# A change to a kernel

A Trainium2 kernel in raw Bass. Each change is traced through the code before it is run; then its result is given, and at the end why.

## The inputs

From the reference program:

~~~python
D_MODEL = 1024
BATCH = 1
SEQ = 2048
DEPTH = 1
CTX_LEN = 256
GRID_W = 64
EXPAND = 2
MIX_WIDTH = EXPAND * D_MODEL
HGRN_WIDTH = MIX_WIDTH // 2
FOURIER_WIDTH = MIX_WIDTH - HGRN_WIDTH
HGRN_HEAD_DIM = 128
HGRN_HEADS = HGRN_WIDTH // HGRN_HEAD_DIM
FOURIER_GROUPS = 4
FOURIER_GROUP_DIM = FOURIER_WIDTH // FOURIER_GROUPS
IN_WIDTH = 5 * HGRN_WIDTH + 2 * FOURIER_WIDTH
CHUNK = 32
POS_BASE = 10000.0
EPS = 1e-6
F_MIN = 1e-6
kernel_name = "hybrid_hgrn2_fnet_prefix"
F32 = jnp.float32
_drawn_inputs = setup_inputs
def setup_inputs(seed: int = 0) -> dict:
    key = jax.random.key(seed)
    ks = jax.random.split(key, 14)
    d = D_MODEL
    nrm = lambda k, s: jax.random.normal(k, s, dtype=F32)
    return {
        "x": nrm(ks[0], (BATCH, SEQ, d)),
        "c": nrm(ks[1], (BATCH, d)),
        "ctx": nrm(ks[2], (BATCH, CTX_LEN, d)),
        "c_ctx": nrm(ks[3], (d,)),
        "norm_w": 1.0 + 0.02 * nrm(ks[4], (DEPTH, d)),
        "w_ada": 0.5 * d ** -0.5 * nrm(ks[5], (DEPTH, d, 3 * d)),
        "b_ada": 0.01 * nrm(ks[6], (DEPTH, 3 * d)),
        "w_in": d ** -0.5 * nrm(ks[7], (DEPTH, d, IN_WIDTH)),
        "lower_bounds": 1.0 + 0.1 * nrm(ks[8], (2, DEPTH, HGRN_WIDTH)),
        "hgrn_norm_w": 1.0 + 0.02 * nrm(ks[9], (DEPTH, HGRN_WIDTH)),
        "w_fourier": FOURIER_GROUP_DIM ** -0.5 * nrm(ks[10], (DEPTH, FOURIER_GROUPS, FOURIER_GROUP_DIM, FOURIER_GROUP_DIM)),
        "b_fourier": 0.01 * nrm(ks[11], (DEPTH, FOURIER_WIDTH)),
        "w_out": MIX_WIDTH ** -0.5 * nrm(ks[12], (DEPTH, MIX_WIDTH, d)),
        "final_norm_w": 1.0 + 0.02 * nrm(ks[13], (d,)),
    }
def setup_inputs(seed=0):
    import zlib
    import numpy as np
    out = dict(_drawn_inputs(seed))
    spreads = {}
    factors = {'ctx': 51.148,
     'c_ctx': 64.0,
     'norm_w': 8.0,
     'b_ada': 8.0,
     'hgrn_norm_w': 27.864,
     'b_fourier': 51.017,
     'final_norm_w': 7.815}
    for name, (base, spread) in spreads.items():
        noise = np.random.default_rng([zlib.crc32(name.encode()), seed]).standard_normal(out[name].shape)
        drawn = base * np.exp(spread * noise) if base else spread * noise
        out[name] = __import__('jax').numpy.asarray(drawn.astype(out[name].dtype))
    for name, factor in factors.items():
        out[name] = (out[name] * factor).astype(out[name].dtype)
    return out
~~~

## The kernel

This version passes the check below. Parts that the changes do not touch are left out, as marked.

~~~python
from contextlib import ExitStack
from dataclasses import dataclass
import concourse.bass as bass
import numpy as np
from concourse import mybir
from concourse.alu_op_type import AluOpType as ALU
F32 = mybir.dt.float32
F32R = mybir.dt.float32r
U8 = mybir.dt.uint8
ACT = mybir.ActivationFunctionType
AX = mybir.AxisListType
P = 128
D = 1024
SEQ = 2048
CTX = 256
GRID_W = 64
KT = D // P
HEADS = 8
# ... lines 19 to 25 left out
NG = SEQ // GRP
# ... lines 27 to 31 left out
def mm3(nc, out, st_hi, st_lo, mv_hi, mv_lo, start, stop):
    nc.tensor.matmul(out, st_hi, mv_hi, start=start, stop=False)
    nc.tensor.matmul(out, st_hi, mv_lo, start=False, stop=False)
    return nc.tensor.matmul(out, st_lo, mv_hi, start=False, stop=stop)
def mm3_by_columns(nc, out, st_hi, st_lo, mv_hi, mv_lo, stop):
    n = out.shape[-1]
    for st, mv in ((st_hi, mv_hi), (st_hi, mv_lo), (st_lo, mv_hi)):
        for cols in (slice(0, n // 2), slice(n // 2, n)):
            last = nc.tensor.matmul(out[:, cols], st, mv[:, cols], start=False, stop=stop and st is st_lo and cols.stop == n)
    return last
# ... lines 42 to 46 left out
class Room:
# ... lines 48 to 53 left out
    def clear(self, pool, but=()):
# ... lines 55 to 60 left out
    def at(self, name, shape, offset, dt=F32):
        return self.nc.alloc_sbuf_tensor_at(f"{self.stage}_{name}", shape, dt, offset=offset)
    def slab(self, name, size):
        self.sb(name, [P, size], U8)
# ... lines 65 to 80 left out
W = 256
H_GROUP = KT * GRP * 4
N_BLOCKS = HG // W
KB = 1024
WORK = 78 * KB
HALF_LINE = 64
@dataclass
class Handover:
# ... lines 89 to 99 left out
    stored: list
# ... lines 101 to 107 left out
    all_stored: int
def front(nc, block, r, work, spare, bank, x_rows, ctx_rows, w_ada, w_in, conds, b_ada, b_ada_cols, norm_w_cols, bounds_cols, row_codes, col_code, masks_in,
          ident, masks, one_minus_lb, h_base, h_hi, h_lo, states, value_rows, tokens, waves_even, waves_odd, waves_mid, middle, middle_col, pair_stored, mid_here, pieces, gate_row):
    H = D // 2
    CT = CTX // P
    NB = N_BLOCKS
    HC = KT * CTX * 4
    VALUE_BLOCK = (0, 1, 5, 14)
    BLOCK_V3, BLOCK_F, BLOCK_Q = 6, 12, 13
    HOME = (0, 1, 0, 0, 0, 0, 1, 1, 1, 1, 1, 1, 0, 1, 0)
    def block_c(h):
        return 2 + h if h < 3 else 4 + h
    EVENS, ODDS = 3, 2
    EVEN_N, ODD_N = (HALF + 2) // EVENS, HALF // ODDS
    E_STEPS, STEPS = EVENS * KT, (EVENS + ODDS) * KT
    FILLS = [*((0, f) for f in range(KT + 1)), (1, KT), *((1, f) for f in range(KT)), (2, KT), (2, 0), (3, KT), *((2, f) for f in range(1, KT))]
    WAVE_FILL = len(FILLS)
    FIRST_FILL = WAVE_FILL + (EVENS + ODDS) * FG
    UNITS = 3 * NG
    LAST_FILL = FIRST_FILL + UNITS
    WAVE_STORE = 3 * KT
    FIRST_STORE = WAVE_STORE + (EVENS + ODDS) * FG
    LAST_STORE = FIRST_STORE + UNITS
    WAVE_BANKS = (0, 1, 2, 3, 5, 6, 7)
    def wave_bank(n_fill):
        return bank[WAVE_BANKS[(n_fill - WAVE_FILL) % len(WAVE_BANKS)]]
    def fill_of(n, f):
        return LAST_FILL + f if n == NB - 1 and f < KT else FILLS.index((n, f))
    def store_of(n, f):
        return LAST_STORE + f if n == NB - 1 else KT * n + f
# ... lines 138 to 144 stand in the diff
    lo = [r.at("lo0", [P, KT, W], work + 16384, F32R), r.at("lo1", [P, KT, W], work + 36864, F32R)]
    out = [r.at(f"out{i}", [P, 2, W], work + 24576 + 2048 * i) for i in range(2)]
    rows_sc = r.at("rows_sc", [P, GRP], work + 24576)
    stage0 = [r.at(f"stage{b}", [P, D], work + 28672 + 4096 * b) for b in range(4)]
    TMP = 3
    tmp = [r.at(f"tmp{i}", [P, GRP], work + 45056 + 2048 * i) for i in range(TMP)]
    col = r.at("col", [P, H], work + 51200)
    junk = r.at("junk", [P, D], work + 53248)
    v_ctx = r.at("v_ctx", [P, CT, HG], work + 45056)
    key = r.at("key", [P, 2, CTX], work + 53248)
    gate = r.at("gate", [P, 2, CTX], work + 55296)
    key_t = r.at("key_t", [P, 2, CT, P], work + 57344)
    state = r.at("state", [P, 2, P], work + 59392)
    little = work + 76 * KB
    w_raw = [r.at(f"w_raw{i}", [P, FG, 2 * P], at) for i, at in enumerate((spare, spare + 4 * KB, work + 60 * KB, work + 64 * KB))]
    w_fold, w_low = ([r.at(f"{n}{k}", [P, FG, P], work + (30 + 4 * k) * KB, dt) for k in range(KT)] for n, dt in (("w_fold", F32), ("w_low", F32R)))
    w_high = [r.at(f"w_high{k}", [P, FG, P], work + (28 + 4 * k) * KB, F32R) for k in range(KT)]
    w_odd = [r.at(f"w_odd{k}", [P, FG, P], work + 2 * k * KB) for k in range(KT)]
    w_mid = r.at("w_mid", [P, KT, 2 * FG], spare + 11712, F32R)
    even_at, odd_at = ([work + at * KB + HALF_LINE for at in places] for places in ((68, 72, 16, 20), (68, 72, 60, 64)))
    token_hi = [[r.at(f"token_hi{o}{i}", [P, GRP], at, F32R) for i, at in enumerate(places)] for o, places in enumerate((even_at, odd_at))]
    token_raw, token_lo = ([[r.at(f"{n}{o}{i}", [P, GRP], at + 2 * KB, dt) for i, at in enumerate(places)]
                            for o, places in enumerate((even_at, odd_at))] for n, dt in (("token_raw", F32), ("token_lo", F32R)))
    here = [r.at(f"here{i}", [P, GRP], spare + 2 * KB * i) for i in range(2)]
    both = [r.at(f"both{i}", [P, GRP], spare + (4 + 2 * i) * KB) for i in range(2)]
    there = r.at("there", [P, GRP + 1], spare + 8 * KB)
    mid_out = r.at("mid_out", [2 * FG, EVEN_N], spare + 10304)
    mid_rows = r.at("mid_rows", [FG, HALF + 2], spare)
# ... lines 173 to 180 left out
    stage_c = [r.at(f"stage_c{b}", [P, D], hc_base + HC + 4096 * b) for b in range(CT)]
    row0 = [r.at(f"row0{b}", [P, H], h_base + 2048 * b) for b in range(4)]
    row2 = [r.at(f"row2{b}", [P, H], hc_base + 2048 * b) for b in range(4)]
# ... lines 184 to 203 left out
    stored = [r.sem(f"stored{i}") for i in range(2)]
# ... lines 205 to 234 left out
    def slot(s):
# ... lines 236 to 273 left out
    def _(sp):
# ... lines 275 to 307 left out
        def load_tokens(s):
# ... lines 309 to 314 left out
            sp.dma_start(slot(s)[1][:, 0:n], tokens[odd][k * P:(k + 1) * P, at:at + n]).then_inc(token_here[s % 4], DMA)
# ... lines 316 to 374 left out
    def _(v):
# ... lines 376 to 384 left out
        def split_rows(g):
            for k in range(KT):
                e = g * KT + k
                v.wait_ge(modulated, e + 1)
                nc.vector.tensor_copy(h_hi[g][:, k, :], tmp[e % TMP][:]).then_inc(split_hi, 1)
                v.wait_ge(split_hi, e + 1)
                nc.vector.tensor_tensor(h_lo[g][:, k, :], tmp[e % TMP][:], h_hi[g][:, k, :].bitcast(F32),
# ... lines 392 to 401 left out
        def split_block(p, landed, size=W):
            b = HOME[p]
            v.wait_ge(w_here, landed * DMA)
            nc.vector.tensor_copy(hi[b][:, :, 0:size], raw[:, :, 0:size]).then_inc(hi_done, 1)
            v.wait_ge(hi_done, p + 1)
            nc.vector.tensor_tensor(lo[b][:, :, 0:size], raw[:, :, 0:size], hi[b][:, :, 0:size].bitcast(F32),
                                    ALU.subtract).then_inc(lo_done, 1)
        def weigh(h):
# ... lines 410 to 412 left out
            for d in range(2):
                last = nc.vector.tensor_scalar(key[:, d, :], key[:, d, :], one_minus_lb[:, d, h:h + 1], None, ALU.mult)
# ... lines 415 to 430 left out
        def pair_tokens(i):
# ... lines 432 to 434 left out
            nc.vector.tensor_tensor(here[b][:], h_hi[g][:, k, :].bitcast(F32), h_lo[g][:, k, :].bitcast(F32), ALU.add)
            if g:
                nc.vector.tensor_tensor(there[:, GRP:GRP + 1], h_hi[3][:, k, 0:1].bitcast(F32), h_lo[3][:, k, 0:1].bitcast(F32), ALU.add)
            nc.vector.tensor_tensor(there[:, 0:GRP], h_hi[3 - g][:, k, :].bitcast(F32), h_lo[3 - g][:, k, :].bitcast(F32),
# ... lines 439 to 467 left out
        def tokens_low(s):
            odd, j, k = step_of(s)
            high, whole, low = slot(s)
            n = loaded_columns(s)
            v.wait_ge(token_high_done, s + 1)
            if not odd and n < EVEN_N:
                nc.vector.tensor_copy(high[:, n:EVEN_N], h_hi[2][:, k, 0:EVEN_N - n])
                nc.vector.tensor_copy(low[:, n:EVEN_N], h_lo[2][:, k, 0:EVEN_N - n])
# ... lines 476 to 488 left out
        nc.vector.tensor_scalar(one_minus_lb[:], lb_inv[:], -1.0, 1.0, ALU.mult, ALU.add).then_inc(lb_done, 1)
# ... lines 490 to 589 left out
    def _(act):
# ... lines 591 to 617 left out
        def evacuate_rows(n, f):
# ... lines 619 to 621 left out
            wait_count(act, stored[o], n_store // 2 * DMA)
# ... lines 623 to 628 left out
            act.dma_start(token_rows[:, 2 * f:2 * f + 2, n * W:(n + 1) * W], out[o][:]).then_inc(stored[o], DMA)
# ... lines 630 to 641 left out
        def tokens_high(s):
            n = loaded_columns(s)
            act.wait_ge(token_here[s % 4], (s // 4 + 1) * DMA)
            nc.scalar.activation(slot(s)[0][:, 0:n], slot(s)[1][:, 0:n], ACT.Copy).then_inc(token_high_done, 1)
# ... lines 646 to 655 left out
        def evacuate_wave(turn, group):
# ... lines 657 to 659 left out
            n_fill, n_store = WAVE_FILL + FG * turn + group, WAVE_STORE + FG * turn + group
# ... lines 661 to 663 left out
            act.wait_ge(stored[o], n_store // 2 * DMA)
            nc.scalar.activation(flat, wave_bank(n_fill)[:, 0:size], ACT.Copy).then_inc(evacuated, 1)
            act.wait_ge(evacuated, n_fill + 1)
            act.dma_start(rows_out[group * P:(group + 1) * P, j * size:(j + 1) * size], flat).then_inc(stored[o], DMA)
        def evacuate_first(name, unit):
            n_fill, n_store = FIRST_FILL + unit, FIRST_STORE + unit
            o, group = n_store % 2, unit % NG
            act.wait_ge(product, n_fill + 1)
            act.wait_ge(stored[o], n_store // 2 * DMA)
# ... lines 673 to 675 left out
            act.dma_start(pieces[name][0:P, group * GRP:(group + 1) * GRP], flat).then_inc(stored[o], DMA)
# ... lines 677 to 699 left out
        act.dma_start(masks[:], masks_in).then_inc(masks_in_sem, DMA)
# ... lines 701 to 779 left out
        for group in range(FG):
            evacuate_wave(EVENS + ODDS - 1, group)
        for unit in range(NG):
            evacuate_first("key_f", unit)
        for unit in range(NG, 2 * NG):
            evacuate_first("key_b", unit)
            if unit == NG:
                mid_rows_high()
        for unit in range(2 * NG, 3 * NG):
            evacuate_first("query", unit)
# ... lines 790 to 792 left out
    def _(pe):
# ... lines 794 to 813 left out
        def rows_fill(n, f, p):
# ... lines 815 to 819 left out
            for u in range(2):
                t = 2 * f + u
                at = slice(t % TPG * P, (t % TPG + 1) * P) if f < KT else slice(u * P, (u + 1) * P)
                a_hi, a_lo = (h_hi[t // TPG], h_lo[t // TPG]) if f < KT else (hc_hi, hc_lo)
                for k in range(KT):
                    last = mm3(nc, bank[n_fill % 4][:, u * W:(u + 1) * W], a_hi[:, k, at], a_lo[:, k, at],
                               hi[b][:, k, :], lo[b][:, k, :], k == 0, k == KT - 1)
            last.then_inc(product, 1)
        def first_values(g):
# ... lines 829 to 832 left out
            for k in range(KT):
                pe.wait_ge(split_done, g * KT + k + 1)
                for f in (2 * g, 2 * g + 1):
                    for u in range(2):
                        at = slice((f % 2 * 2 + u) * P, (f % 2 * 2 + u + 1) * P)
                        last = mm3(nc, bank[f % 2 * 2 + u][:, 0:W], h_hi[g][:, k, at], h_lo[g][:, k, at],
                                   hi[b][:, k, :], lo[b][:, k, :], k == 0, k == KT - 1)
# ... lines 840 to 843 left out
        def context_forget(h):
# ... lines 845 to 848 left out
            for d in range(2):
                for k in range(KT):
                    last = mm3(nc, ps_z[:, d, :], hi[b][:, k, d * P:(d + 1) * P], lo[b][:, k, d * P:(d + 1) * P],
# ... lines 852 to 877 left out
        def first_unit(p, at, unit):
            b, n_fill, group = HOME[p], FIRST_FILL + unit, unit % NG
            if unit % NG == 0:
                pe.wait_ge(lo_done, p + 1)
            pe.wait_ge(evacuated, n_fill - 3)
            for k in range(KT):
                operands = (bank[n_fill % 4][:], hi[b][:, k, at:at + P], lo[b][:, k, at:at + P], h_hi[group][:, k, :], h_lo[group][:, k, :])
                if k and unit >= 2 * NG:
                    last = mm3_by_columns(nc, *operands, k == KT - 1)
                else:
                    last = mm3(nc, *operands, k == 0, k == KT - 1)
            last.then_inc(product, 1)
        def wave_step(s):
            odd, j, k = step_of(s)
            size = ODD_N if odd else EVEN_N
            high, whole, low = slot(s)
# ... lines 894 to 897 left out
            for group in range(FG):
                n_fill = WAVE_FILL + FG * turn + group
                if k == 0:
                    pe.wait_ge(evacuated, n_fill - (3 if turn == 0 else len(WAVE_BANKS) - 1))
                    if turn == 1 and group == 0:
                        pe.wait_ge(key_t_copied, HEADS)
                        pe.wait_ge(s_copied, HEADS)
                done = mm3(nc, wave_bank(n_fill)[:, 0:size], w_high[k][:, group, :], w_low[k][:, group, :], high[:, 0:size], low[:, 0:size],
                           k == 0, k == KT - 1)
                if k == KT - 1:
                    done.then_inc(product, 1)
            if not odd:
# ... lines 910 to 913 left out
                done = nc.tensor.matmul(ps_mid[0:FG, :], w_mid[:, k, 0:FG], low[:, 0:size], start=False, stop=k == KT - 1)
            if not odd or k < KT - 1:
                done.then_inc(step_done, 1)
# ... lines 917 to 981 left out
        for unit in range(NG):
            first_unit(BLOCK_F, 0, unit)
        residual_gate(0)
        for unit in range(NG, NG + 2):
            first_unit(BLOCK_F, P, unit)
        residual_gate(1)
        for unit in range(NG + 2, 2 * NG):
            first_unit(BLOCK_F, P, unit)
        for unit in range(2 * NG, 2 * NG + 3):
            first_unit(BLOCK_Q, 0, unit)
# ... lines 992 to 997 left out
    return Handover(z_done=z_done, sig_done=sig_done, key_t_copied=key_t_copied, s_done=s_done, s_copied=s_copied, s_out=s_out,
                    gate_row_done=gate_row_done, gate_added=gate_added, gate_out=gate_out, product=product, evacuated=evacuated,
                    stored=stored, masks_in=masks_in_sem, mid_here=mid_here, wave_fills=FIRST_FILL, first_fills=LAST_FILL, all_fills=LAST_FILL + KT,
                    keys_stored=(FIRST_STORE + 2 * NG) // 2 * DMA, queries_stored=(FIRST_STORE + UNITS) // 2 * DMA,
                    all_stored=(LAST_STORE + KT) // 2 * DMA)
BASE = 8
MID = BASE // 2
LEVELS = (BASE, 16, 32, 64)
MASKED = 3
def score_masks():
    s, t = np.arange(P)[:, None], np.arange(P)[None, :]
    masks = np.zeros((P, 2, MASKED, P), np.uint8)
    for d in range(2):
        a, b = (s, t) if d == 0 else (P - 1 - s, P - 1 - t)
        masks[:, d, 0] = (a // BASE == b // BASE) & (a <= b)
        masks[:, d, 1] = (b // BASE % 2 == 1) & (a // BASE == b // BASE - 1)
        masks[:, d, MASKED - 1] = a // 16 < b // 16
    return masks
@dataclass
class Leaving:
    product: list
    proj_done: object
    proj_copied: object
    proj_stored: list
    key_t_copied: list
    o_copied: list
    o_stored: list
    w_here: object
    all_products: int
    all_units: int
    units_of_head: int
    steps: int
    outputs: object
    rows_out: object
    chain: object
def heads(nc, block, r, front_room, work, spare, bank, handed, w_in, one_minus_lb, ident, masks, h_hi, h_lo, states, value_rows, scratch, o_rows):
    PROD, OPS, GATED, CHAIN, TOT = 8, 6, 7, 5, 5
    KEYS_T, INC, OUT = 6, 7, 8
    BANK_OF = (1, 2, 2, 2)
    PARTS = [slice(at, at + 32) for at in range(0, P, 32)]
    PIECE_SLOT = (0, 1, 0, 1, 0)
    PIECES_OF = [[(name, h + 1) for name in OF_NEXT] + [(name, h) for name in OF_THIS] for h in range(HEADS - 2)]
    PIECES_OF += [[(name, HEADS - 1) for name in OF_NEXT] + [("gate_f", HEADS - 2)],
                  [("gate_a", HEADS - 2)] + [(name, HEADS - 1) for name in OF_THIS]]
# ... lines 1042 to 1051 stand in the diff
    def tiles(n, offset):
        return r.at(n, [P, TPG, P], offset)
    raw = r.at("raw", [P, KT, P], HC)
    hi = [r.at(f"hi{b}", [P, KT, P], at, F32R) for b, at in enumerate((HC + 2 * row, GATE_W))]
    lo = [r.at(f"lo{b}", [P, KT, P], at, F32R) for b, at in enumerate((HC + 4 * row, GATE_W + 2 * row))]
    projected = [piece(f"projected{b}", at) for b, at in enumerate((QUERY_W, GATE_W + 6 * row))]
    query = [piece(f"query{d}", VALUES + (6 + d) * row) for d in range(2)]
    key = [piece(f"key{d}", HC + (6 + d) * row) for d in range(2)]
    PLANES_AT = (RAW, spare + 3 * row)
    two_planes = lambda n, offset: r.at(n, [P, 2, GRP], offset)
    query_planes = [two_planes(f"query_planes{d}", PLANES_AT[d] + d * row) for d in range(2)]
    key_planes = [two_planes(f"key_planes{d}", PLANES_AT[d] + (1 - d) * row) for d in range(2)]
    query_far = [query_planes[d][:, d, :] for d in range(2)]
    key_far = [key_planes[d][:, 1 - d, :] for d in range(2)]
    query_turned = [query_planes[d][:, 1 - d, :] for d in range(2)]
    key_turned = [key_planes[d][:, d, :] for d in range(2)]
    value = [[tiles(f"value{d}{b}", at + d * row) for b, at in enumerate((VALUES, GATE_W + 4 * row))] for d in range(2)]
    gate = [piece(f"gate{d}", VALUES + (2 + d) * row) for d in range(2)]
    inverse = [piece(f"inverse{d}", VALUES + (4 + d) * row) for d in range(2)]
    first_half = [piece(f"first_half{d}", QUERY_W + (1 + d) * row) for d in range(2)]
    key_t = [tiles(f"key_t{d}", QUERY_W + (3 + d) * row) for d in range(2)]
    state = [r.at(f"state{d}", [P, TPG + 1, P], QUERY_W + 5 * row + d * (TPG + 1) * P * 4) for d in range(2)]
    total = [r.at(f"total{d}", [P, 2 * GRP // BASE], QUERY_W + 15 * KB + d * KB // 2) for d in range(2)]
    near = [tiles(f"near{d}", at) for d, at in enumerate((GATE_W + 7 * row, LITTLE))]
    score = [tiles(f"score{g}", spare + g * row if g < NG - 1 else RAW + 3 * row) for g in range(NG)]
    o = [tiles(f"o{d}", OUT_ROWS + d * row) for d in range(2)]
    ps_proj = bank[4:6]
# ... lines 1079 to 1131 left out
        at = 2 * GRP // BASE - 2 * GRP // b
        return total[d][:, at:at + GRP // b]
    def halves_at(h, g, slot):
        return sum(map(len, SLOTS_OF[h][:g])) + SLOTS_OF[h][g].index(slot) if slot in SLOTS_OF[h][g] else None
# ... lines 1136 to 1139 left out
    def outputs(pe, h, g):
        n, b = NG * h + g, g % 2
        for d in range(2):
            wait_count(pe, copied[d], MASKED * n + MASKED)
            wait_count(pe, chained[d], CHAIN * n + TPG)
            for t in range(TPG):
# ... lines 1146 to 1148 left out
                done = nc.tensor.matmul(ps[d][2][:, t, :], tile(query_far[d], t), state[d][:, before, :], start=g < NG // 2, stop=True)
            done.then_inc(product[d], 1)
    def rows_out(act, h, g):
        n = NG * h + g
        for d in range(2):
            wait_count(act, product[d], PROD * n + OUT)
            wait_count(act, o_stored[d], n * DMA)
            if n == 0:
                for sem in handed.stored:
                    act.wait_ge(sem, handed.all_stored)
            nc.scalar.activation(o[d][:], ps[d][2][:], ACT.Copy).then_inc(o_copied[d], 1)
        for d in range(2):
            wait_count(act, o_copied[d], n + 1)
            t = group_of(d, g) * GRP
            act.dma_start(o_rows[d][t:t + GRP, bass.ds(h * P, P)].rearrange("(t p) n -> p t n", p=P),
                          o[d][:]).then_inc(o_stored[d], DMA)
    def chain(v, h, g):
        n = NG * h + g
        for j in range(TPG):
            for d in range(2):
                t = j if d == 0 else TPG - 1 - j
                wait_count(v, chained[d], CHAIN * n + j + 1)
                if j == 0:
                    wait_count(v, product[d], PROD * n + INC)
                    wait_count(v, totalled[d], TOT * n + TOT)
                nc.vector.scalar_tensor_tensor(state[d][:, j + 1, :], state[d][:, j, :], total_of(d, P)[:, j:j + 1],
                                               ps[d][1][:, t, :], ALU.mult, ALU.add).then_inc(chained[d], 1)
    @block.gpsimd
    def _(pool):
        def turn(h, first=0):
            for j, (name, head) in list(enumerate(PIECES_OF[h]))[first:]:
                wait_count(pool, lo_done, FIRST_PIECE[h] + j)
                pool.dma_start(raw[:], w_view[:, :, bass.ds(PIECES[name][0] + head * P, P)]).then_inc(w_here, DMA)
        pool.wait_ge(handed.product, handed.wave_fills)
        name, head = PIECES_OF[0][0]
        pool.dma_start(raw[:], w_view[:, :, bass.ds(PIECES[name][0] + head * P, P)]).then_inc(w_here, DMA)
        pool.wait_ge(handed.product, handed.first_fills)
        for d in range(2):
# ... lines 1187 to 1192 stand in the diff
        for h in range(1, HEADS - 1):
            turn(h)
            if h == 2:
                for d in range(2):
                    pool.wait_ge(product[d], PROD * NG * h)
                    pool.wait_ge(o_stored[d], NG * h * DMA)
                front_room.clear(pool)
        turn(HEADS - 1)
    @block.sync
    def _(sp):
        def start_state(h):
            for d in range(2):
                wait_count(sp, chained[d], CHAIN * NG * h)
                sp.dma_start(state[d][:, TPG, :], states[d][bass.ds(h * P, P), :]).then_inc(start_here[d], DMA)
        def load(h, g, parts=("key", "value", "query"), after=None):
            for d in range(2):
                t = group_of(d, g) * GRP
                if "key" in parts:
                    if after is not None:
                        wait_count(sp, product[d], PROD * after + 1)
                        wait_count(sp, operand[d], OPS * after + 2)
                    sp.dma_start(key[d][:], scratch[key_names[d]][bass.ds(h * P, P), t:t + GRP]).then_inc(key_here[d], DMA)
            for d in range(2):
                t = group_of(d, g) * GRP
                sem, b = loaded[d][g % 2], g % 2
                if "value" in parts:
                    sp.dma_start(value[d][b][:], value_rows[t:t + GRP, bass.ds(h * P, P)].rearrange("(t p) n -> p t n", p=P)
# ... lines 1220 to 1222 left out
        def first_loads():
            for o_stage in range(2):
                sp.wait_ge(handed.stored[o_stage], handed.keys_stored)
            sp.wait_ge(handed.z_done, HEADS)
            sp.wait_ge(handed.s_done, HEADS)
            load(0, 0, ("key", "value"))
            for o_stage in range(2):
                sp.wait_ge(handed.stored[o_stage], handed.queries_stored)
            sp.wait_ge(handed.s_out, HEADS * 2 * DMA)
            load(0, 0, ("query",))
            sp.wait_ge(handed.product, handed.first_fills)
            start_state(0)
            sp.wait_ge(handed.gate_row_done, N_BLOCKS)
            sp.wait_ge(handed.product, handed.all_fills)
            for o_stage in range(2):
                sp.wait_ge(handed.stored[o_stage], handed.all_stored)
            sp.wait_ge(handed.gate_out, N_BLOCKS * DMA)
        def turn(h, last):
            if h:
                start_state(h)
            for g in range(NG):
                if g == NG - 1 and last:
                    break
                if g < NG - 1:
                    load(h, g + 1, after=NG * h + g)
                else:
                    for b in range(2):
                        wait_count(sp, proj_stored[b], (FIRST_UNIT[h] // 2 + 6) * DMA)
                    load(h + 1, 0, after=NG * h + g)
        first_loads()
        for h in range(HEADS - 1):
            turn(h, False)
# ... lines 1255 to 1261 stand in the diff
                return
            unit, half = n // 2, n % 2
            j, group = unit // NG, unit % NG
            b = PIECE_SLOT[j]
            if group == 0 and half == 0:
                wait_count(pe, lo_done, FIRST_PIECE[h] + j + 1)
            if half == 0:
                if unit < 2:
                    wait_count(pe, proj_copied, FIRST_UNIT[h])
# ... lines 1271 to 1282 stand in the diff
            for d in range(2):
                wait_count(pe, operand[d], OPS * n + 2 + i)
                if i == 0:
                    wait_count(pe, chained[d], CHAIN * n)
                else:
                    wait_count(pe, o_copied[d], n)
                for t in range(TPG):
                    for part in PARTS:
                        done = nc.tensor.matmul(meeting(ps[d][BANK_OF[i]][part, t, part], d, LEVELS[i]), tile(key_far[d], t)[:, part],
                                                meeting(tile(query_far[d], t)[:, part], d, LEVELS[i]), start=True, stop=True)
                done.then_inc(product[d], 1)
        def step(h, g, last):
            n, b = NG * h + g, g % 2
            project_half(h, g, 0)
            for d in range(2):
                wait_count(pe, loaded[d][b], (2 * h + g // 2 + 1) * LOADS * DMA)
                wait_count(pe, operand[d], OPS * n + 1)
                for t in range(TPG):
                    for part in PARTS:
                        for half, keys in enumerate((first_half[d], key[d])):
                            done = nc.tensor.matmul(half_block(ps[d][0][part, t, part], d, half), tile(keys, t)[:, part],
                                                    half_block(tile(query[d], t)[:, part], d, half), start=True, stop=True)
                done.then_inc(product[d], 1)
            if n == 0:
                pe.wait_ge(handed.evacuated, handed.all_fills)
            level_in_parts(n, 0)
            for slot in range(1, 3):
                project_half(h, g, slot)
            level_in_parts(n, 1)
            for slot in range(3, 5):
                project_half(h, g, slot)
            for d in range(2):
                wait_count(pe, operand[d], OPS * n + 4)
            for t in range(TPG):
                for pair in range(2):
                    for d in range(2):
                        s, q = (2 * pair, 2 * pair + 1) if d == 0 else (2 * pair + 1, 2 * pair)
                        done = nc.tensor.matmul(ps[d][2][PARTS[s], t, PARTS[q]], tile(key_far[d], t)[:, PARTS[s]], tile(query_far[d], t)[:, PARTS[q]],
                                                start=True, stop=True)
                        if t == TPG - 1 and pair == 1:
                            done.then_inc(product[d], 1)
            for d in range(2):
                wait_count(pe, operand[d], OPS * n + 5)
            for t in range(TPG):
                for side in range(2):
                    for d in range(2):
                        done = nc.tensor.matmul(ps[d][2][PARTS[2 * d + side], t, (1 - d) * 64:(2 - d) * 64], joint_key(d)[:, 2 * t + d, side, :],
                                                joint_query(d)[:, 2 * t + 1 - d, :, :], start=True, stop=True)
                        if t == TPG - 1 and side == 1:
                            done.then_inc(product[d], 1)
            for slot in range(5, 8):
                project_half(h, g, slot)
            for d in range(2):
                wait_count(pe, operand[d], OPS * n + OPS)
                wait_count(pe, copied[d], MASKED * n + 1)
                wait_count(pe, returned[d], 2 * (n + 1))
                for t in range(TPG):
                    done = nc.tensor.transpose(ps[d][0][:, t, :], tile(key_far[d], t), ident[:])
                done.then_inc(product[d], 1)
            project_half(h, g, 8)
            for d in range(2):
                wait_count(pe, key_t_copied[d], n + 1)
                wait_count(pe, copied[d], MASKED * n + 2)
                for t in range(TPG):
                    done = nc.tensor.matmul(ps[d][1][:, t, :], key_t[d][:, t, :], value[d][b][:, t, :], start=True, stop=True)
                done.then_inc(product[d], 1)
# ... lines 1349 to 1351 left out
        pe.wait_ge(handed.sig_done, HEADS)
        pe.wait_ge(handed.gate_added, N_BLOCKS)
        pe.wait_ge(handed.key_t_copied, HEADS)
        pe.wait_ge(handed.s_copied, HEADS)
# ... lines 1356 to 1361 left out
    def _(act):
        def split_high(h, j):
# ... lines 1364 to 1366 left out
            nc.scalar.activation(hi[PIECE_SLOT[j]][:], raw[:], ACT.Copy).then_inc(hi_done, 1)
# ... lines 1368 to 1371 left out
        def evacuate(h, g, slot):
            n = halves_at(h, g, slot)
            if n is None or n % 2 == 0:
                return
            unit = n // 2
            j, group = unit // NG, unit % NG
            name, head = PIECES_OF[h][j]
            wait_count(act, proj_done, FIRST_UNIT[h] + unit + 1)
            wait_count(act, proj_stored[unit % 2], (FIRST_UNIT[h] // 2 + unit // 2) * DMA)
            nc.scalar.activation(projected[unit % 2][:], ps_proj[unit % 2][:], PIECES[name][1],
                                 scale=PIECES[name][2]).then_inc(proj_copied, 1)
            wait_count(act, proj_copied, FIRST_UNIT[h] + unit + 1)
            act.dma_start(scratch[name][bass.ds(head * P, P), group * GRP:(group + 1) * GRP],
                          projected[unit % 2][:]).then_inc(proj_stored[unit % 2], DMA)
            if group == 0 and j + 1 < len(PIECES_OF[h]):
                split_high(h, j + 1)
        def step(h, g, last):
            n = NG * h + g
            for slot in range(5):
                evacuate(h, g, slot)
# ... lines 1392 to 1397 left out
            for slot in range(5, 9):
                evacuate(h, g, slot)
# ... lines 1400 to 1414 left out
    def _(v):
        def split_low(h, j):
            wait_count(v, hi_done, FIRST_PIECE[h] + j + 1)
            b = PIECE_SLOT[j]
            nc.vector.tensor_tensor(lo[b][:], raw[:], hi[b][:].bitcast(F32), ALU.subtract).then_inc(lo_done, 1)
        def split_due(h, g, level):
            for j in range(len(PIECES_OF[h]) - 1):
                step, slot = [(i, slot) for i, slots in enumerate(SLOTS_OF[h]) for slot in slots][2 * NG * j + 2]
                if (step, 1 if slot < 3 else 2 if slot < 5 else 5 if slot > 6 else 4) == (g, level):
# ... lines 1424 to 1430 left out
        def join_scores(h, g):
            n = NG * h + g
            for d in range(2):
                whole = score[group_of(d, g)]
                v.wait_ge(copied[d], MASKED * n + 1)
                v.wait_ge(copied[1 - d], MASKED * (NG * h + NG - 1 - g) + MASKED)
                nc.vector.tensor_tensor(whole[:], whole[:], near[d][:], ALU.add).then_inc(joined[d], 1)
        def copy_scores(d, g, c, bank):
            into = near[d] if c == 0 and g >= NG // 2 else score[group_of(d, g)]
            dst, mask, src = into[:], masks[:, d, c:c + 1, :], ps[d][bank][:]
# ... lines 1441 to 1443 left out
        def prepare(h, g, part):
            n, b = NG * h + g, g % 2
            for d in range(2):
                if part == 0:
                    wait_count(v, key_here[d], (n + 1) * DMA)
                    nc.vector.tensor_scalar(key[d][:], key[d][:], one_minus_lb[:, d, bass.ds(h, 1)], None,
# ... lines 1450 to 1480 left out
        def far_operands(h, g):
            n = NG * h + g
            for d in range(2):
# ... lines 1484 to 1490 left out
                wait_count(v, copied[d], MASKED * n)
                nc.vector.tensor_tensor(total_of(d, BASE), f[:, :, 0], f[:, :, BASE - 1], ALU.mult).then_inc(totalled[d], 1)
        def next_level(n, d, i):
# ... lines 1494 to 1516 left out
            wait_count(v, copied[d], MASKED * n + min(i, MASKED - 1))
            nc.vector.tensor_tensor(total_of(d, 2 * size), tot[:, :, 0, 0], tot[:, :, 1, 0], ALU.mult).then_inc(totalled[d], 1)
        def step(h, g, last):
            n, b = NG * h + g, g % 2
            ends = last and g == NG - 1
            if g < NG // 2:
                if n == 0:
                    v.wait_ge(handed.mid_here, 5 * DMA)
                clear_scores(h, g)
            if n == 0:
                v.wait_ge(score_cleared, 2)
                v.wait_ge(handed.masks_in, DMA)
# ... lines 1529 to 1547 left out
            for d in range(2):
                if g >= NG // 2:
                    v.wait_ge(joined[d], NG // 2 * h + g - NG // 2 + 1)
                else:
                    wait_count(v, copied[d], MASKED * n + 1)
# ... lines 1553 to 1565 left out
            for d in range(2):
                copy_scores(d, g, MASKED - 1, 2)
# ... lines 1568 to 1585 left out
        nc.vector.tensor_copy(hi[0][:], raw[:]).then_inc(hi_done, 1)
        split_low(0, 0)
        v.wait_ge(handed.s_done, HEADS)
# ... lines 1589 to 1592 left out
        v.wait_ge(handed.gate_row_done, N_BLOCKS)
# ... lines 1594 to 1627 left out
def tail(nc, block, r, heads_room, base, bank, left, ident, tables_in, chan_in, sign_cols_in, sign_row_in, w_fourier, b_cols_in, waves_even, waves_odd, middle, middle_col, gate_f, gate_a, y_f,
         x_rows, row_codes, col_code, w_out, o_rows, gate_row, hgrn_cols_in, final_norm_w, out_rows):
    CC = FC // P
    H = D // 2
    F_FIRST = 6
    FOLD, SMALL_W, TAB = 0, 64 * KB + HALF_LINE, 80 * KB + 2 * HALF_LINE
    PARTS, ROWS, LITTLE = 144 * KB + 2 * HALF_LINE, 176 * KB + 3 * HALF_LINE, 204 * KB + 3 * HALF_LINE
    TAB_PLACE = (0, 2, 1, 3)
    def at(name, shape, offset, dt=F32):
        return r.at(name, shape, base + offset, dt)
# ... lines 1638 to 1644 left out
    fold_hi, fold_lo = (at(n, [P, SEQ], FOLD + HALF_LINE + 33280 + 8 * KB * i, F32R) for i, n in enumerate(("fold_hi", "fold_lo")))
    fold = at("fold", [P, SEQ], FOLD + HALF_LINE + 33280 + 16 * KB)
    mid_st = at("mid_st", [MID_K, HALF], FOLD + HALF_LINE + 33280 + 24 * KB, F32R)
    mid_w = at("mid_w", [MID_K, FC], FOLD + 33280 + 28 * KB + 2 * HALF_LINE, F32R)
    mid_w_whole = at("mid_w_whole", [FG, FC], FOLD + 33280 + 29 * KB + 2 * HALF_LINE)
# ... lines 1650 to 1654 left out
    cw_hi, cw_lo = (at(n, [P, 2, FC], SMALL_W + HALF_LINE + (8 + 4 * i) * KB, F32R) for i, n in enumerate(("cw_hi", "cw_lo")))
# ... lines 1656 to 1660 left out
    raw_sign_row, sign_row = at("raw_sign_row", [1, 2], LITTLE + 2 * KB + 288), at("sign_row", [1, 2], LITTLE + 2 * KB + 320, F32R)
    mid_hi, mid_lo = (at(n, [1, FC], LITTLE + i * KB, F32R) for i, n in enumerate(("mid_hi", "mid_lo")))
    sign_cols = at("sign_cols", [P, QT, 2], LITTLE + 2 * KB, F32R)
    raw_sign = at("raw_sign", [P, QT, 2], LITTLE + 2 * KB + 32)
    mid_in = at("mid_in", [P, 1], LITTLE + 2 * KB + 352)
    mid_col = at("mid_col", [FG, 1], LITTLE + 2 * KB + 384)
    b_cols = at("b_cols", [P, FW // P], LITTLE + 2 * KB + 64)
    def w_slot(k):
        return FOLD + HALF_LINE + (k - KT) * 8 * KB if k >= KT else TAB + (2 * TAB_PLACE[k // 2] + k % 2) * 8 * KB
# ... lines 1670 to 1680 left out
    res_gate, fnw, work, tmp = (at(n, [P, D], ROWS + (8 + 4 * i) * KB) for i, n in enumerate(("res_gate", "fnw", "work", "tmp")))
    row, col = (at(n, [P, H], ROWS + (24 + 2 * i) * KB) for i, n in enumerate(("row", "col")))
    hn = at("hn", [P, HEADS], LITTLE + 2 * KB + 96)
    eps = at("eps", [P, 1], LITTLE + 2 * KB + 128)
    stat = at("stat", [P, 3, HEADS], LITTLE + 2 * KB + 160)
    fin = at("fin", [P, 3], LITTLE + 2 * KB + 256)
# ... lines 1687 to 1693 left out
        return (r.sem(n) for n in names)
# ... lines 1695 to 1699 left out
    g_here, stored = ([r.sem(f"{n}{c}") for c in range(CC)] for n in ("g_here", "stored"))
# ... lines 1701 to 1763 left out
        r.clear(pool, but=LATE)
        heads_room.clear(pool, but=LATE)
    @block.sync
    def _(sp):
# ... lines 1768 to 1771 left out
        def load_u(n):
            group = slice(n * P, (n + 1) * P)
            sp.dma_start(u[0][n % 2][:], waves_even[group, 0:HALF + 1]).then_inc(u_here[n % 2], DMA)
            sp.dma_start(u[1][n % 2][:, 0:HALF], waves_odd[group, :]).then_inc(u_here[n % 2], DMA)
# ... lines 1776 to 1780 left out
        def store_y(n, c):
            at = n * FC + c * P
            sp.wait_ge(y_gated, 2 * n + c + 1)
            sp.dma_start(y_f[at:at + P, :], g[c][:]).then_inc(stored[c], DMA)
# ... lines 1785 to 1822 left out
        for n in range(FG):
# ... lines 1824 to 1829 left out
            else:
                sp.wait_ge(p_done, 8 * FG)
                for c in range(CC):
                    sp.wait_ge(stored[c], (FG - 1) * DMA)
                load_f(0)
                load_f(1)
            for c in range(CC):
                store_y(n, c)
                if n < FG - 1:
                    sp.wait_ge(stored[c], (n + 1) * DMA)
# ... lines 1840 to 1846 left out
        for c in range(CC):
            sp.wait_ge(stored[c], FG * DMA)
# ... lines 1849 to 1873 left out
    def _(v):
# ... lines 1875 to 1961 left out
        def reduce_squares(t):
            v.wait_ge(squared, t + 1)
            wait_count(v, inverted, t)
            nc.vector.tensor_reduce(stat[:, 0, :], by_head(work[:]), AX.X, ALU.add).then_inc(reduced, 1)
# ... lines 1966 to 2098 left out
    def _(act):
# ... lines 2100 to 2145 left out
        def square(t):
            act.wait_ge(summed, t + 1)
            wait_count(act, reduced, t)
            nc.scalar.activation(work[:], o[0][t % 2][:], ACT.Square).then_inc(squared, 1)
# ... lines 2150 to 2222 left out
        act.wait_ge(stored[0], FG * DMA)
# ... lines 2224 to 2250 left out
    def _(pe):
        def channel_weights(n):
# ... lines 2253 to 2257 left out
            for i in range(2):
                for half in (slice(0, P), slice(P, FC)):
                    for k in range(CC):
                        done = nc.tensor.matmul(ps_w[i][:, 0, half], chan[:, i, k, :], w[:, k, half],
                                                start=k == 0, stop=k == CC - 1)
                if i:
                    for half in (slice(0, P), slice(P, FC)):
                        for k in range(CC):
                            done = nc.tensor.matmul(ps_mid_w[:, half], chan_mid[:, n, k, :], w[:, k, half],
                                                    start=k == 0, stop=k == CC - 1)
                done.then_inc(cw_done, 1)
# ... lines 2269 to 2275 left out
        def channels(n):
            if n:
                pe.wait_ge(top_copied, 2 * n)
            for f in range(8):
# ... lines 2280 to 2285 left out
                for t in range(2):
                    tile = f % 2 * 2 + t
                    at = slice(a * QUART + tile * P, a * QUART + (tile + 1) * P)
                    done = mm3(nc, ps_p[f % 4][:, t, :], fold_hi[:, at], fold_lo[:, at],
                               cw_hi[:, a // 2, :], cw_lo[:, a // 2, :], True, a >= 2)
                    if a < 2:
                        at = slice((1 - a) * QUART + tile * P, (1 - a) * QUART + (tile + 1) * P)
                        done = nc.tensor.matmul(ps_p[f % 4][:, t, :], mid_st[:, at], mid_w[:], start=False, stop=True)
                done.then_inc(p_done, 1)
        def waves(n, c):
# ... lines 2296 to 2300 left out
            for a in A_ORDER:
# ... lines 2302 to 2306 left out
                if a % 2:
                    for t in range(QT):
                        done = mm3(nc, ps_y[a][:], p_hi[a][:, t, ch], p_lo[a][:, t, ch], tab_hi[a][:, t, :], tab_lo[a][:, t, :],
                                   t == 0, t == QT - 1)
                else:
                    for i, out in enumerate((slice(0, EIGHTH), slice(EIGHTH, QUART))):
                        for t in range(QT // 2):
                            at = i * QT // 2 + t
                            done = mm3(nc, ps_y[a][:, out], p_hi[a][:, at, ch], p_lo[a][:, at, ch], tab_hi[a][:, t, out], tab_lo[a][:, t, out],
                                       t == 0, t == QT // 2 - 1 and (a, i) != (0, 0))
                        if a == i == 0:
                            nc.tensor.matmul(ps_y[0][:, out], mid_hi[0:1, ch], signs, start=False, stop=False)
                            done = nc.tensor.matmul(ps_y[0][:, out], mid_lo[0:1, ch], signs, start=False, stop=True)
                done.then_inc(y_done, 1)
# ... lines 2321 to 2328 left out
        def f_part(t, first, end):
# ... lines 2330 to 2333 left out
            for k in range(first, end):
                if t == 0:
                    pe.wait_ge(w_lo_done, k + 1)
                for j in range(2):
                    cols = slice(j * H, (j + 1) * H)
                    last = mm3(nc, ps_o[t % 3][j][:], f_hi[s][:, k, :], f_lo[s][:, k, :], w_hi[KT + k][:, cols], w_lo[KT + k][:, cols],
# ... lines 2340 to 2342 left out
        def a_part(t, half):
            pe.wait_ge(a_lo_done, t + 1)
            for i in range(half * KT // 2, (half + 1) * KT // 2):
# ... lines 2346 to 2348 left out
                for j in range(2):
                    cols = slice(j * H, (j + 1) * H)
                    last = mm3(nc, ps_o[t % 3][j][:], a_hi[a_set(t)][:, k, :], a_lo[a_set(t)][:, k, :], w_hi[k][:, cols], w_lo[k][:, cols],
# ... lines 2352 to 2390 left out
                turn_heads(t + 1)
            a_part(t, 1)
            if t == 0:
                f_part(2, F_FIRST, KT)
            elif t + 2 < NT:
                f_part(t + 2, 0, KT)
    return LATE
def program(nc, x, ctx, w_ada, b_ada, w_in, w_fourier, w_out, final_norm_w, conds, b_ada_cols, norm_w_cols, bounds_cols,
            hgrn_cols, b_fourier_cols, row_codes, col_code, masks_in, tables, chan_tables, sign_cols, sign_row, out):
    def scratch(name, shape):
        return nc.dram_tensor(name, shape, F32).ap()
    gate_row = scratch("residual_gate", (1, D))
    states = [scratch(f"context_state{d}", (HG, P)) for d in range(2)]
    value_rows = scratch("value_rows", (SEQ, HG))
    middle, middle_col = scratch("middle", (2 * FG, HALF)), scratch("middle_col", (FG, 1))
    tokens = [scratch(f"token_{name}", (D, HALF)) for name in ("sums", "differences")]
    waves_even, waves_odd, waves_mid = scratch("waves_even", (FG * P, HALF + 2)), scratch("waves_odd", (FG * P, HALF)), scratch("waves_mid", (2 * FG, HALF + 2))
    o_rows = [scratch(f"head_out{d}", (SEQ, HG)) for d in range(2)]
    pieces = {name: scratch(f"piece_{name}", (HG, SEQ)) for name in PIECES}
    y_f = scratch("fourier_out", (FW, SEQ))
    with Room(nc, "all") as r, Room(nc, "head") as heads_room:
        ident = r.sb("ident", [P, P])
        r.sb("lead", [P, HALF_LINE], U8)
        base = r.slab("room", TAIL_ROOM)
        spare = r.slab("spare", SPARE)
        pair_stored = [r.sem(f"pair_stored{i}") for i in range(2)]
        mid_here = r.sem("mid_here")
# ... lines 2418 to 2425 stand in the diff
            with Room(nc, "front") as front_room:
                handed = front(nc, block, front_room, work, spare, bank, x[0], ctx[0], w_ada, w_in, conds, b_ada, b_ada_cols, norm_w_cols,
                               bounds_cols, row_codes, col_code, masks_in, ident, masks, one_minus_lb, base, h_hi, h_lo, states,
                               value_rows, tokens, waves_even, waves_odd, waves_mid, middle, middle_col, pair_stored,
                               mid_here, pieces, gate_row)
                left = heads(nc, block, heads_room, front_room, work, spare, bank, handed, w_in, one_minus_lb, ident, masks, h_hi, h_lo,
                             states, value_rows, pieces, o_rows)
            with Room(nc, "tail") as tail_room:
                late = tail(nc, block, tail_room, heads_room, base, bank, left, ident, tables, chan_tables, sign_cols, sign_row,
                            w_fourier[0].rearrange("g c d -> (g c) d"), b_fourier_cols, waves_even, waves_odd, middle, middle_col,
                            pieces["gate_f"], pieces["gate_a"], y_f, x[0], row_codes, col_code, w_out, o_rows, gate_row, hgrn_cols, final_norm_w, out[0])
        with nc.Block() as block:
            @block.gpsimd
            def _(pool):
                for sem in (*late, *pair_stored, mid_here):
                    pool.sem_clear(sem)
def as_columns(v):
    return np.ascontiguousarray(np.asarray(v).reshape(-1, P).T)
def position_codes():
    quarter = D // 4
    omega = np.power(np.float32(10000.0), -np.arange(quarter, dtype=np.float32) / np.float32(quarter))
    def code(n):
        angle = (np.arange(n, dtype=np.float32)[:, None] * omega[None, :]).astype(np.float64)
        return np.concatenate([np.sin(angle), np.cos(angle)], axis=-1).astype(np.float32)
    return code(SEQ // GRID_W), code(GRID_W)
AS_GIVEN = ["x", "ctx", "w_ada", "b_ada", "w_in", "w_fourier", "w_out", "final_norm_w"]
def kernel(**inputs):
# ... lines 2453 to 2458 left out
    given |= {
# ... lines 2460 to 2465 left out
        "row_codes": np.repeat(row_code, GRID_W, axis=0), "col_code": col_code, "masks": score_masks(),
# ... lines 2467 to 2476 left out
~~~

## The check

Each version is built for the chip and then run in the instruction-level simulator with its race detector on. The run must end, and the outputs must be finite and agree with the reference within bounds. A version can fail by a data race, a semaphore race, a deadlock, NaN or inf, wrong values, a read of memory that it has not written, or a refusal by the build. The simulator fills memory that was never written with NaN and refuses most reads of bytes that still belong to an earlier tile.

## Change 1, to the kernel above

~~~diff
--- before.py
+++ after.py
@@ -138,7 +138,7 @@
     T_FILLS = NG * KT
     E_ALL = T_FILLS + KT
     TILES = NT + CT
-    hc_base = work + 60 * KB
+    hc_base = work + 60 * KB - HALF_LINE
     hc_hi, hc_lo = r.at("hc_hi", [P, KT, CTX], hc_base, F32R), r.at("hc_lo", [P, KT, CTX], hc_base + HC, F32R)
     raw = r.at("raw", [P, KT, W], work)
     hi = [r.at("hi0", [P, KT, W], work + 8192, F32R), r.at("hi1", [P, KT, W], work + 28672, F32R)]
@@ -1042,10 +1042,9 @@
     EIGHT = (0, 1, 3, 4, 5, 7, 8, 9)
     SLOTS_OF = [[tuple(range(10))] * NG] * (HEADS - 2) + [[EIGHT] * NG, [EIGHT] * (NG - 1) + [()]]
     FIRST_PIECE = [sum(map(len, PIECES_OF[:h])) for h in range(HEADS + 1)]
-    BY_COLUMNS = {(0, 0): 20, **{(h, 0): 22 for h in range(1, HEADS - 1)}, (HEADS - 2, 1): 10, (HEADS - 2, 2): 15,
-                  (HEADS - 1, 0): 22, (HEADS - 1, 1): 22, (HEADS - 1, 2): 10}
     FIRST_UNIT = [NG * n for n in FIRST_PIECE]
-    HC, VALUES, QUERY_W, RAW, GATE_W, OUT_ROWS, LITTLE = (work + i * KB for i in (60, 44, 28, 0, 8, 24, 76))
+    RAW = work
+    HC, VALUES, QUERY_W, GATE_W, OUT_ROWS, LITTLE = (work + HALF_LINE + i * KB for i in (60, 44, 28, 8, 24, 76))
     row = 2 * KB
     def piece(n, offset):
         return r.at(n, [P, GRP], offset)
@@ -1187,6 +1186,8 @@
             pool.memset(first_half[d][:], 0.0).then_inc(near_cleared, 1)
         pool.wait_ge(handed.product, handed.all_fills)
         pool.wait_ge(handed.gate_out, N_BLOCKS * DMA)
+        for sem in handed.stored:
+            pool.wait_ge(sem, handed.all_stored)
         for d in range(2):
             pool.memset(near[d][:], 0.0).then_inc(score_cleared, 1)
         turn(0, first=1)
@@ -1255,7 +1256,6 @@
         turn(HEADS - 1, True)
     @block.tensor
     def _(pe):
-        by_columns = {(h, g): BY_COLUMNS.get((h, g), 0) for h in range(HEADS) for g in range(NG)}
         def project_half(h, g, slot):
             n = halves_at(h, g, slot)
             if n is None:
@@ -1271,12 +1271,8 @@
                 else:
                     wait_count(pe, proj_copied, FIRST_UNIT[h] + unit - 1)
             for k in range(half * KT // 2, (half + 1) * KT // 2):
-                operands = (ps_proj[unit % 2][:], hi[b][:, k, :], lo[b][:, k, :], h_hi[group][:, k, :], h_lo[group][:, k, :])
-                if k and slot and by_columns[h, g] > 0:
-                    by_columns[h, g] -= 1
-                    done = mm3_by_columns(nc, *operands, k == KT - 1)
-                else:
-                    done = mm3(nc, *operands, k == 0, k == KT - 1)
+                done = mm3(nc, ps_proj[unit % 2][:], hi[b][:, k, :], lo[b][:, k, :], h_hi[group][:, k, :], h_lo[group][:, k, :],
+                           k == 0, k == KT - 1)
             if half == 1:
                 done.then_inc(proj_done, 1)
         def level_in_parts(n, i):
@@ -2418,8 +2414,8 @@
         bank = [r.ps(f"bank{i}") for i in range(8)]
         work = base + 128 * KB + 3 * HALF_LINE
         with Room(nc, "hidden") as s:
-            masks = s.at("masks", [P, 2, MASKED, P], work + WORK, U8)
-            one_minus_lb = s.at("one_minus_lb", [P, 2, HEADS], work + WORK + 2 * MASKED * P)
+            masks = s.at("masks", [P, 2, MASKED, P], work + WORK + HALF_LINE, U8)
+            one_minus_lb = s.at("one_minus_lb", [P, 2, HEADS], work + WORK + HALF_LINE + 2 * MASKED * P)
             h_hi = [s.at(f"h_hi{g}", [P, KT, GRP], base + g * H_GROUP, F32R) for g in range(NG)]
             h_lo = [s.at(f"h_lo{g}", [P, KT, GRP], base + (NG + g) * H_GROUP, F32R) for g in range(NG)]
         with nc.Block() as block:
~~~

### Trace

1. The hunks, in order.
- Front: `hc_base` drops by 64 bytes. This moves `hc_hi`, `hc_lo`, `stage_c` and `row2`.
- Heads: `BY_COLUMNS` is removed. `RAW` stays at `work`, while `HC`, `VALUES`, `QUERY_W`, `GATE_W`, `OUT_ROWS` and `LITTLE` rise by 64.
- Pool: waits on both `handed.stored` are added before the memsets of `near`.
- PE: the `by_columns` table goes, and `project_half` always calls `mm3` into banks 4 and 5.
- Program: `masks` and `one_minus_lb` rise by 64.

2. Matmul hunk. The branch `if k and slot and by_columns[h, g] > 0` issued each of three products over two 256-column halves. `mm3` issues them over 512 columns, with `start=k == 0` on the first and `stop=k == KT - 1` on the last. The Trainium skill's PSUM page limits a matmul output to one 2 KiB bank; 512 fp32 is exactly that, and the k = 0 trip already used this form. Each output column gets the same products in the same order. `done` is still the last matmul and carries `proj_done` when `half == 1`. `mm3_by_columns` is still defined for `first_unit`, and no printed line still names `BY_COLUMNS`. This closes.

3. Heads map, offsets from `work`. Does any head tile now overlap another?
- RAW: planes of d = 0 cover 0 to 6 KB and `score3` 6 to 8 KB. A 64-byte gap follows.
- From 8 KB + 64: `hi1` to 12, `lo1` to 16, `value[*][1]` to 20, `projected1` to 22, `near0` to 24, `o` to 28 (each + 64).
- From 28 KB + 64: `projected0` to 30, `first_half` to 34, `key_t` to 38, `state` 2 × 2560 bytes to 43, `total` 2 × 512 to 44.
- From 44 KB + 64: `value[*][0]` to 48, `gate` to 52, `inverse` to 56, `query` to 60, `raw` to 64, `hi0` to 68, `lo0` to 72, `key` to 76, `near1` to 78 KB + 64.
- `masks` now starts at 78 KB + 64, where `near1` ends.
All groups from 8 KB up move together, so nothing new overlaps inside the heads.

4. Front map around `hc_base`. `HC` is 8 × 256 × 4 = 8192, so `hc_hi` is 61376 to 69568 and `hc_lo` ends at 77760, 64 below `little`. Below it, `state` starts at 59392 and holds 2 × 128 × 4 = 1024 bytes, ending at 60416. The printed tiles leave 61376 free among the context tiles. `w_low7` (58 to 60 KB) does now meet the first 64 bytes of `hc_hi`, and the fourth `w_raw` meets the first 64 of `hc_lo`. The `w_raw` and `w_low` fills are in left-out lines. `w_raw` already covered most of `hc_hi`, and a context product reads both `hc_hi` and `hc_lo` through `mm3`. The `w_low7` overlap with `hc_hi` is new; its ordering is not printed.

5. Pool memset of `near`. `near0` now covers 22 KB + 64 to 24 KB + 64, so it reaches into front `out0`, which starts at 24 KB and is read by ACT's DMA. Is that ordered? The added `pool.wait_ge(sem, handed.all_stored)` covers both `stored` semaphores. `all_stored` is the full count that `rows_out` also waits for. The DMA page makes a full completion count mean that the transfer is done, so this closes. It cannot deadlock on printed lines: the stores belong to ACT's front program, and the only head tile that pool has loaded by then is the first `raw`.

6. `o` at 24 KB + 64 to 28 KB + 64 reaches the first 64 bytes of front `hi1`. `rows_out` waits for head products, which PE issues after its front program. `first_half`, 30 KB + 64 to 34 KB + 64, lies inside `hi1`, and its memset follows `handed.product >= first_fills`. BLOCK_Q has home 1 and its last unit is counted there; the last value block, 14, has home 0. Both close.

7. First head `raw` load, after `wave_fills`: 60 KB + 64 to 64 KB + 64. This is precisely the odd token slot at 60 KB + 64, 4 KB long. Every wave product that reads tokens is complete by that count. `hi0` and `lo0`, up to 72 KB + 64, also cover finished token slots. Closed.

8. First loads, before `gate_row_done`. Values reach 48 KB + 64, query 60 KB + 64, key 76 KB + 64.
- `v_ctx` spans 44 to 52 KB; `sp.wait_ge(handed.s_done, HEADS)` precedes the value load.
- Key's last 64 bytes lie at `little`. The even and odd token slots at 72 KB + 64 already ended at 76 KB + 64, so those bytes were already overwritten during the waves.
- Bytes 48 KB to 48 KB + 64 are newly written this early. Does the residual-gate stage hold weights there? `residual_gate` runs among the first units, and its operand buffers are in left-out lines. V waits for `handed.gate_row_done` before its first head `turn`, which does not tell where that buffer lies. This stays open; no printed line puts a live tile there.

9. State load: slot TPG of `state1` ends at 43 KB + 64, inside front `lo1` (36 to 44 KB), after `first_fills`. `value[*][1]` loads come after `all_fills`, when `lo0` is finished. Closed.

10. `masks` and `one_minus_lb`: 2 × 3 × 128 = 768 bytes, then 64. The end moves from `base` + 207 KB to `base` + 207 KB + 64, since `work` + 78 KB is `base` + 206 KB + 192. Does the slab `room` contain that? `TAIL_ROOM` is not printed. The last printed tail tile in LITTLE ends near `base` + 206 KB + 580, so it does not settle the size. Were the slab exactly 207 KB, `one_minus_lb` would meet `spare`. The scalar reads use the tensor name, so writer and readers move together. The new address is a multiple of 4 bytes.

11. Tail against shifted heads. `near1` now ends over the tail's `sign_cols` (`work` + 78 KB), which formerly met `masks`. V's last `copy_scores` reads `masks` after its last join reads `near`, so an ordering after the masks' last reader also covers `near`. `value[1][0]` now crosses the tail's ROWS boundary at `work` + 48 KB; the tail loads there are left out.

12. Weighing. The printed lines give no fault. The riskiest new printed access is the memset of `near0` into `out0`, closed by the added `stored` waits. Hidden risks, in order met: front `hc_hi` against `w_low7`, then the early values at 48 KB against residual-gate weights (a race), then the slab's end, then the tail. The consistent shift and the targeted wait make a pass the likelier forecast, with a data race as the main alternative.

Verdict before the run: it passes the check (chance of passing: 63 in 100).

### Result

The version passed the check.

## Why change 1 passed

A near version failed with a data race:

~~~text
RaceCondition: Single-core race (core 0)
WRITE(head_near0_5708) without proper synchronization with prior op READ(front_out0_67) that updates front_stored0 to 512, but this WRITE only waited on front_stored0 >= 464. The prior op is SDMA packets on HWDGE queue of Activation (qActDynamicHW) engines 0,1,2,3,4,5,6,7,8,9,10,11,12,13,14,15 (#87 on engine 0).
[cut]
~~~

From that version to this one:

~~~diff
--- before.py
+++ after.py
@@ -1187,4 +1187,6 @@
         pool.wait_ge(handed.product, handed.all_fills)
         pool.wait_ge(handed.gate_out, N_BLOCKS * DMA)
+        for sem in handed.stored:
+            pool.wait_ge(sem, handed.all_stored)
         for d in range(2):
             pool.memset(near[d][:], 0.0).then_inc(score_cleared, 1)
~~~

The easiest break was `near0`. With the extra `HALF_LINE` it spans `work` + 22 KB + 64 to 24 KB + 64, so its last 64 bytes lie in front's `out0`, which starts at `work + 24576`. Without the shift it would end exactly at 24 KB.

ACT's final front stores read `out0` by DMA. `handed.product` counts matmul fills and `handed.gate_out` counts other transfers, so neither shows that those reads have ended. The added loop over `handed.stored` with `pool.wait_ge(sem, handed.all_stored)` does.

The count: LAST_STORE is 24 + 5 × 4 + 12 = 56, and (56 + 8) // 2 × 16 = 512. The near version lacks only this loop. Its message names the write of `head_near0`, the read of `front_out0`, the needed 512 and a guaranteed 464, that is three 16-count increments short. The rule comes from the message and from the DMA page: only the full completion count shows that a transfer is done. The matmul edit keeps the products and `start` on k = 0, with a one-bank output.

The trace in hindsight. The forecast was right. Step 5 decided it: it found the `near0` and `out0` overlap and the wait that closes it, the pair in the near version's message. Recounts agree: `hc_hi` 61376 to 69568, `w_low7` 58 to 60 KB, `state1` ending at 43 KB + 64, `one_minus_lb` ending at `base` + 207 KB + 64.

Steps 4, 8, 10 and 11 rested partly on left-out lines: the `w_low` fills, the residual-gate weights, `TAIL_ROOM` and the tail's loads. The pass settles these for the build and the simulator's race detector, not for the chip, which was not run.

To carry over. When a group of hand-placed tiles is shifted by a few bytes, recompute each end against the earlier stage's tiles, and for every new overlap with a DMA source check that the writer waits for the full count of those stores, not for the compute that preceded them.
